# A change to a kernel

A Trainium2 kernel in Tile. Each change is traced through the code before it is run; then its result is given, and at the end why.

## The inputs

From the reference program:

~~~python
D_MODEL = 1024
BATCH = 1
SEQ = 512
DEPTH = 1
N_META = 16
BLOCK = 128
META_PAD = BLOCK - N_META
RET_HEADS = 4
RET_DK = D_MODEL // 8
RET_DV = D_MODEL // 4
DIFF_HEADS = 8
DIFF_HD = D_MODEL // 16
DIFF_VD = 2 * DIFF_HD
CONV_WIDTH = D_MODEL
CONV_K = 3
N_BRANCH = 3
BRANCH_W = D_MODEL
D_FF = 4 * D_MODEL
EPS = 1e-6
NEG_INF = -1e30
IN_WIDTHS = (RET_HEADS * RET_DK, RET_HEADS * RET_DK, RET_HEADS * RET_DV, RET_HEADS * RET_DV,
             2 * DIFF_HEADS * DIFF_HD, 2 * DIFF_HEADS * DIFF_HD, DIFF_HEADS * DIFF_VD,
             CONV_WIDTH, CONV_WIDTH, CONV_WIDTH, N_BRANCH * D_MODEL)
D_IN = sum(IN_WIDTHS)
CHUNK = 64
Q_BLOCK = 128
SB_HEADS = 8
SB_HEAD_DIM = 64
GLA_HEADS = 4
GLA_HEAD_DK = 128
GLA_HEAD_DV = 256
GATE_RANK = 16
GATE_TAU = 16.0
D_FF_2 = 2816
CONV_W = 3
N_BRANCHES = 2
SB_WIDTH = SB_HEADS * SB_HEAD_DIM
GLA_K_WIDTH = GLA_HEADS * GLA_HEAD_DK
GLA_V_WIDTH = GLA_HEADS * GLA_HEAD_DV
_drawn_inputs = setup_inputs
def setup_inputs(seed=0):
    out = dict(first_inputs(seed))
    for name, value in second_inputs(seed + 1).items():
        if name != "x":
            out[name + "_2"] = value
    return out
def setup_inputs(seed=0):
    import zlib
    import numpy as np
    out = dict(_drawn_inputs(seed))
    spreads = {}
    factors = {'diff_subln_w': 4.377,
     'gla_head_norm_2': 5.211,
     'norm_mix_post_2': 3.504,
     'norm_ffn_pre_2': 3.202,
     'conv_b_2': 5.115,
     'norm_ffn_post_2': 4.911}
    for name, (base, spread) in spreads.items():
        noise = np.random.default_rng([zlib.crc32(name.encode()), seed]).standard_normal(out[name].shape)
        drawn = base * np.exp(spread * noise) if base else spread * noise
        out[name] = __import__('jax').numpy.asarray(drawn.astype(out[name].dtype))
    for name, factor in factors.items():
        out[name] = (out[name] * factor).astype(out[name].dtype)
    return out
~~~

## The kernel

This version passes the check below. Parts that the changes do not touch are left out, as marked.

~~~python
import math
from collections import deque
from contextlib import ExitStack
import numpy as np
import concourse.bass as bass
import concourse.tile as tile
from concourse import mybir
from concourse._compat import with_exitstack
F32 = mybir.dt.float32
F32R = mybir.dt.float32r
U32 = mybir.dt.uint32
AF = mybir.ActivationFunctionType
ALU = mybir.AluOpType
P = 128
DM = 1024
SEQ = 512
META = 16
LT = META + SEQ
EPS = 1e-6
NCH = DM // P
DFF2 = 2816
NF2 = DFF2 // P
LAM_INIT = 0.8 - 0.6 * math.exp(0.0)
DIFF_HD = 64
_VECS = [("norm1", 8), ("norm2", 8), ("final", 8), ("conv", 24), ("subln", 1),
# ... lines 26 to 31 left out
NV = _o
_SLABS = [("rq", 2), ("rk", 2), ("rv", 4), ("rg", 4), ("dq", 4), ("dk", 4), ("dv", 4),
# ... lines 34 to 42 left out
NSLAB = _o
LW = 7 * 64 + P
_CONSTS = [("ident", P), ("ret", 4 * LT), ("dist", LT), ("tri", P),
# ... lines 46 to 50 left out
NC_ = _o
# ... lines 52 to 54 left out
XR = [(META, SEQ)]
NBIG = 16
NSTK = 6
NATT = 7
NROW = 6
NBLK = 5
JO = [0, 512, 896, 1152]
@with_exitstack
def hybrid_then_sb_gla_kernel(ctx, tc, xT, meta2T, vecs, lamv, consts, wlr, wgk, slabs, yT):
    nc = tc.nc
    V, S, G = nc.vector, nc.scalar, nc.gpsimd
    class InOrder:
        def matmul(self, *a, **k):
            return tc.keep_in_program_order(nc.tensor.matmul(*a, **k))
        def transpose(self, *a, **k):
            return tc.keep_in_program_order(nc.tensor.transpose(*a, **k))
    T = InOrder()
    PSUM = bass.MemoryType.PSUM
    cp = ctx.enter_context(tc.tile_pool(name="cp", bufs=1))
    wp = ctx.enter_context(tc.tile_pool(name="wp", bufs=2))
    bigp = ctx.enter_context(tc.tile_pool(name="bigp", bufs=1))
    sp = ctx.enter_context(tc.tile_pool(name="sp", bufs=2))
    pmm = ctx.enter_context(tc.tile_pool(name="pmm", bufs=2, space=PSUM))
    plg = ctx.enter_context(tc.tile_pool(name="plg", bufs=2, space=PSUM))
    pms = ctx.enter_context(tc.tile_pool(name="pms", bufs=2, space=PSUM))
    dramp = ctx.enter_context(tc.tile_pool(name="dramp", bufs=1, space=bass.MemoryType.DRAM))
    n_ = [0]
    def nm(s):
        n_[0] += 1
        return f"{s}_{n_[0]}"
    def big(dt=F32):
        return bigp.tile([P, 2, LT], dt, tag="big", name=nm("big"), bufs=NBIG)
    def stk(dt=F32):
        return bigp.tile([P, 2, LT], dt, tag="stk", name=nm("stk"), bufs=NSTK)
    def att(dt=F32):
        return bigp.tile([P, 2, LT], dt, tag="att", name=nm("att"), bufs=NATT)
    def flat(t, n):
        return t.rearrange("p a n -> p (a n)")[:, :n]
    def flat2(t):
        return [t[:, :LT], t[:, LT:2 * LT]]
    def row(name, n=LT, dt=F32):
        return sp.tile([P, LT], dt, tag="row", name=nm(name), bufs=NROW)[:, :n]
    def blk(name, dt=F32):
        return sp.tile([P, 1376], dt, tag="blk", name=nm(name), bufs=NBLK)
    def small(shape, tag, bufs=2):
        return sp.tile(shape, F32, tag=tag, name=nm(tag), bufs=bufs)
    def mm():
        return pmm.tile([P, 512], F32, tag="mm", name=nm("mm"))
    def lg():
        return plg.tile([P, 2, 512], F32, tag="lg", name=nm("lg"))
    def ms():
        return pms.tile([P, 512], F32, tag="ms", name=nm("ms"))
    wide, halves = [False], deque()
    def bank():
        if not wide[0]:
            return mm()
        if not halves:
            halves.extend((mm(), ms()))
        return halves.popleft()
    def widen(on):
        wide[0] = on
        halves.clear()
    def mul(eng, out, a, b):
        eng.tensor_tensor(out=out, in0=a, in1=b, op=ALU.mult)
    def add(eng, out, a, b):
        eng.tensor_tensor(out=out, in0=a, in1=b, op=ALU.add)
    def two(ap):
        return ap.rearrange("p (a n) -> p a n", a=2)
    S.preload_act_table_set("natural_log_exp_and_others")
    class Act:
        def __init__(self, n=4):
            self.hi = [big(F32R) for _ in range(n)]
            self.lo = [big(F32R) for _ in range(n)]
        def __call__(self, kc):
            return self.hi[kc // 2][:, kc % 2, :], self.lo[kc // 2][:, kc % 2, :]
    def split(t, hi, lo):
        S.copy(hi, t)
        V.tensor_tensor(out=lo, in0=t, in1=hi.bitcast(F32), op=ALU.subtract)
    def split_w(t, w, hi, lo):
        S.activation(hi, t, AF.Copy, scale=w)
        V.scalar_tensor_tensor(lo, t, w, hi.bitcast(F32), op0=ALU.mult, op1=ALU.subtract)
    def load(src, kc, cols):
        n = kc * cols
        raw = wp.tile([P, 1024], F32, tag="raw", name=nm("raw"), bufs=2)
        hi = wp.tile([P, 1024], F32R, tag="whi", name=nm("whi"), bufs=3)
        lo = wp.tile([P, 1024], F32R, tag="wlo", name=nm("wlo"), bufs=3)
        nc.sync.dma_start(raw[:, :n], src)
        S.copy(hi[:, :n], raw[:, :n])
        V.tensor_tensor(out=lo[:, :n], in0=raw[:, :n], in1=hi[:, :n].bitcast(F32), op=ALU.subtract)
        return (hi[:, :n].rearrange("p (k c) -> p k c", k=kc), lo[:, :n].rearrange("p (k c) -> p k c", k=kc))
    def piece(name, i, kc=8, cols=P):
        return load(slabs[2 * SOFF[name] + i, :, :kc * cols], kc, cols)
# ... lines 147 to 160 left out
    def late(ws, act, ranges):
        todo = [(w, bank(), s, n) for w in ws for s, n in ranges]
        kcn = ws[0][0].shape[1]
        for kcs in (range(kcn - 1), (kcn - 1,)):
            for (wh, wl), p, s, n in todo:
                for kc in kcs:
                    ah, al = act(kc)
                    T.matmul(p[:, :n], wh[:, kc, :], ah[:, s:s + n], start=kc == 0, stop=False)
                    T.matmul(p[:, :n], wh[:, kc, :], al[:, s:s + n], start=False, stop=False)
                    T.matmul(p[:, :n], wl[:, kc, :], ah[:, s:s + n], start=False, stop=kc == kcn - 1)
        return [p[:, :n] for _, p, s, n in todo]
    def prods(name, first, act, s, n, kc=8):
        yield from late([piece(name, first, kc=kc), piece(name, first + 1, kc=kc)], act, [(s, n)])
        for c in range(2, NCH):
            yield prod(piece(name, first + c, kc=kc), act, s, n)
    def run(parts):
        while True:
            try:
                next(parts)
            except StopIteration as e:
                return e.value
    def prod(w, act, s, n, j=0):
        return run(prod_parts(w, act, s, n, j))
    work = deque()
    def fill(n):
        while n > 0 and work:
            try:
                next(work[0])
                n -= 1
            except StopIteration:
                work.popleft()
    def share(n, i, k):
        fill(n * (i + 1) // k - n * i // k)
    def projT(w, act, ranges, j=0):
        for s, n in ranges:
            yield prod(w, act, s, n, j), s, n
    def rsqrt(out, ms_):
        S.activation(out, ms_, AF.Ln, bias=epsc)
        S.activation(out, out, AF.Exp, scale=-0.5)
    def sigmoid(out, t):
        S.activation(out, t, AF.Exp, scale=-1.0)
        S.activation(out, out, AF.Ln, bias=1.0)
        S.activation(out, out, AF.Exp, scale=-1.0)
    class Ssq:
        def __init__(self, n):
            self.acc, self.n, self.first = row("ssq"), n, True
        def add(self, t, scale=1.0, eng=None):
            if self.first:
                S.activation(self.acc[:, :self.n], t, AF.Square, scale=scale)
                self.first = False
            else:
                sq = row("sq", self.n)
                S.activation(sq, t, AF.Square, scale=scale)
                add(eng or V, self.acc[:, :self.n], self.acc[:, :self.n], sq)
        def mean(self, s, n):
            ps = ms()
            T.matmul(ps[:, :n], ones_dm, self.acc[:, s:s + n], start=True, stop=True)
            return ps[:, :n]
    def pr(t, c):
        return t[c // 2][:, c % 2, :]
    def xs(t, c):
        return t[c // 2][:, c % 2, META:]
    def rtile(name):
        return cp.tile([P, LT], F32, tag="rstd", name=name, bufs=2)
    xin = [att() for _ in range(4)]
    vec = cp.tile([P, NV], F32, tag="vec", name="vec")
    nc.sync.dma_start(vec, vecs)
    first = []
    for k in range(2):
        first.append([wp.tile([P, 1024], dt, tag=tag, name=nm(tag), bufs=bufs)
                      for dt, tag, bufs in ((F32, "raw", 2), (F32R, "whi", 3), (F32R, "wlo", 3))])
    def load_x(c):
        nc.sync.dma_start(pr(xin, c), xT[:, c, :])
        split_w(pr(xin, c), vcol("norm1", c), *h1(c))
    def load_half(k, half):
        raw, hi, lo = (t[:, 512 * half:512 * half + 512] for t in first[k])
        nc.sync.dma_start(raw, slabs[2 * SOFF["cc"] + k, :, 512 * half:512 * half + 512])
        split(raw, hi, lo)
    def vcol(name, i=0):
        o = VOFF[name] + i
        return vec[:, o:o + 1]
    ones_dm = cp.tile([P, P], F32, tag="ones_dm", name="ones_dm")
    G.memset(ones_dm, 1.0 / DM)
    ones_eps = cp.tile([P, P], F32, tag="ones_eps", name="ones_eps")
    G.memset(ones_eps, EPS / DM)
    eps2c = cp.tile([P, 1], F32, tag="eps2c", name="eps2c")
    G.memset(eps2c, EPS * EPS)
    ones_vd = cp.tile([P, P], F32, tag="ones_vd", name="ones_vd")
    G.memset(ones_vd, 1.0 / P)
    epsc = cp.tile([P, 1], F32, tag="epsc", name="epsc")
# ... lines 251 to 270 left out
    def stats1():
        psq = lg()
        for a in range(2):
            T.matmul(psq[:, a, :264], ones_dm, sq1.acc[:, 264 * a:264 * a + 264], start=True, stop=True)
        rsqrt(two(R1), psq[:, :, :264])
        mul(V, R1s, R1, R1)
    def const(name, tag=None):
        o, w = COFF[name]
        t = cp.tile([P, w], F32, tag="c_" + (tag or name), name="c_" + name)
        nc.sync.dma_start(t, consts[:, o:o + w])
        return t
    convA = Act()
    widen(True)
    for j in range(4):
# ... lines 285 to 302 left out
        for k in range(2):
# ... lines 304 to 306 left out
            if j == 0:
                if k == 0:
                    stats1()
                mul(V, u[:, W0:], u[:, W0:], R1s[:, W0:])
            V.tensor_scalar_mul(y, u[:, 14:14 + SEQ], vcol("conv", c))
            V.scalar_tensor_tensor(y, u[:, 15:15 + SEQ], vcol("conv", 8 + c), y, op0=ALU.mult, op1=ALU.add)
            V.scalar_tensor_tensor(y, u[:, 16:16 + SEQ], vcol("conv", 16 + c), y, op0=ALU.mult, op1=ALU.add)
            mul(G, y, y, R1[:, META:])
        for k in range(2):
# ... lines 316 to 333 left out
    neglam = cp.tile([P, 1], F32, tag="neglam", name="neglam")
    lv4 = lv.rearrange("p (a d) -> p a d", a=4)
    mul(V, lprod, lv4[:, 0::2, :], lv4[:, 1::2, :])
    V.reduce_sum(lsum, lprod, axis=mybir.AxisListType.X)
    S.activation(lsum, lsum, AF.Exp)
    V.tensor_scalar(neglam, lsum[:, 1:2], lsum[:, 0:1], -LAM_INIT, op0=ALU.subtract, op1=ALU.add)
    subw = cp.tile([P, 1], F32, tag="subw", name="subw")
    S.mul(subw, vcol("subln"), 1.0 - LAM_INIT)
    dacc = [dramp.tile([P, LT], F32, tag=f"dacc{i}", name=f"dacc{i}") for i in range(NCH)]
    dgate = [dramp.tile([P, LT], F32, tag=f"dgate{i}", name=f"dgate{i}") for i in range(2 * NCH)]
    def q_stack(t, s0):
        qA = stk(F32R)
        for m in range(2):
            own, other = slice(64 * m, 64 * m + 64), slice(64 - 64 * m, 128 - 64 * m)
            S.copy(qA[own, m, s0:], t[own, s0:])
            V.tensor_tensor(out=qA[other, m, s0:], in0=t[own, s0:], in1=qA[own, m, s0:].bitcast(F32), op=ALU.subtract)
        return qA
    def k_stack(t):
        kH, kL = stk(F32R), row("klo", LT, F32R)
        for m in range(2):
            own, other = slice(64 * m, 64 * m + 64), slice(64 - 64 * m, 128 - 64 * m)
            S.copy(kH[own, m, :], t[own])
            V.tensor_tensor(out=kL[own], in0=t[own], in1=kH[own, m, :].bitcast(F32), op=ALU.subtract)
            S.copy(kH[other, m, :], t[own])
        return kH, kL
    def qk_parts(out, name, c, act, R, ranges, scale=None):
        w = piece(name, c)
        for s, n in ranges:
            ps = yield from prod_parts(w, act, s, n)
            if scale is None:
                mul(V, out[:, s:s + n], ps, R[:, s:s + n])
            else:
                V.scalar_tensor_tensor(out[:, s:s + n], ps, scale, R[:, s:s + n], op0=ALU.mult, op1=ALU.mult)
            yield
    def branch_parts(c, bname, act, dst):
        a = row("a", SEQ)
        ps = yield from prod_parts(piece(bname, c), act, META, SEQ)
        S.copy(a, ps)
        nc.sync.dma_start(dst[:, META:], a)
        yield
# ... lines 374 to 391 left out
    def gates_beside(n):
        work.extend(gate_parts(*gates.popleft()) for _ in range(n))
    def meta_stack(rows, t, low):
        S.copy(rows[:META], t)
        S.copy(rows[96 - low:96 - low + META], t)
        V.tensor_tensor(out=rows[low:low + META], in0=t, in1=rows[:META].bitcast(F32), op=ALU.subtract)
# ... lines 398 to 446 left out
    def ret_values(h, b):
# ... lines 448 to 461 left out
        rsqrt(rs, mv[:, 1:2])
        V.tensor_scalar(hd["out"][:, b, :], po, mv[:, 0:1], rs, op0=ALU.subtract, op1=ALU.mult)
    def ret_out_parts(h):
        rn = rets.pop(h)["out"]
# ... lines 466 to 481 left out
    def diff_parts(c):
# ... lines 483 to 489 left out
        vm = hd["vm"] = sp.tile([P, P], F32R, tag="qp", name=nm("vm"), bufs=3)
# ... lines 491 to 499 left out
        pt = ms()
        T.transpose(pt[:META, :P], tv[:, :META], ident)
        G.memset(vm.bitcast(F32), 0.0)
        meta_stack(vm, pt[:META, :P], 32)
        yield from parts
        hd["kH"], hd["kL"] = k_stack(t)
        heads[c] = hd
    def diff_logits(c, qb, m, st):
        hd = heads[c]
        if qb == 0 and m == 0:
            hd["tab"], hd["mt"] = row("dtab"), small([P, 4, META], "mt")
            S.mul(hd["tab"], dist, 2.0 ** (2 - c))
        nk = META + P * (qb + 1)
        q0 = META + P * qb
        if m == 0:
            st["p"], st["sm"] = att(), small([P, 4], "sm", 4)
        t, sm = st["p"][:, m, :], st["sm"]
        rows = slice(64 * m, 64 * m + 64)
        lt = lg()
        if nk <= 512:
            parts = [(lt[:, 0, :nk], 0, nk)]
            src, dst, dt = lt[:, 0, :nk], t[:, :nk], hd["tab"][:, 384 - P * qb:]
        else:
            parts = [(lt[:, 0, :264], 0, 264), (lt[:, 1, :264], 264, 264)]
            src, dst, dt = lt[:, :, :264], two(t), two(hd["tab"])
        for o, k0, kn in parts:
            T.matmul(o, hd["q"][:, m, q0:q0 + P], hd["kH"][:, m, k0:k0 + kn], start=True, stop=False)
            T.matmul(o, hd["q"][rows, m, q0:q0 + P], hd["kL"][rows, k0:k0 + kn], start=False, stop=True)
        V.tensor_tensor_reduce(dst, src, dt, scale=-0.125, scalar=3.0e38, op0=ALU.add, op1=ALU.min,
                               accum_out=sm[:, m:m + 1])
        S.activation(t[:, :nk], t[:, :nk], AF.Exp, bias=sm[:, m:m + 1], scale=-1.0, accum_out=sm[:, 2 + m:3 + m])
        if m == 1:
            t0 = st["p"][:, 0, :]
            V.reciprocal(sm[:, 2:4], sm[:, 2:4])
            mul(V, sm[:, 3:4], sm[:, 3:4], neglam)
            V.tensor_scalar_mul(t[:, :nk], t[:, :nk], sm[:, 3:4])
            V.scalar_tensor_tensor(t0[:, :nk], t0[:, :nk], sm[:, 2:3], t[:, :nk], op0=ALU.mult, op1=ALU.add)
            G.tensor_copy(hd["mt"][:, qb, :], t0[:, :META])
    def diff_transpose(c, qb, st):
        hd, prob = heads[c], st["p"][:, 0, :]
        if qb == 0:
            hd["aT"] = [blk("aT", F32R), blk("aT", F32R)]
        pt = ms()
        for j in range(qb + 1):
            T.transpose(pt[:, P * j:P * (j + 1)], prob[:, META + P * j:META + P * (j + 1)], ident)
        for j in range(0, qb + 1, 2):
            n = min(2, qb + 1 - j)
            o, step = JO[j] + P * (qb - j), 384 if j == 0 else P
            hi, lo = (t[:, o:o + 2 * step].rearrange("p (j q) -> p j q", j=2)[:, :n, :P] for t in hd["aT"])
            split(pt[:, P * j:P * (j + n)].rearrange("p (j q) -> p j q", j=n), hi, lo)
    def diff_meta(c):
        hd = heads[c]
        pt = ms()
        for qb in range(4):
            T.transpose(pt[:META, P * qb:P * (qb + 1)], hd["mt"][:, qb, :], ident)
        am = att(F32R)[:, 0, :SEQ]
        G.memset(am[:96].bitcast(F32), 0.0)
        meta_stack(am, pt[:META, :], 64)
        hd["am"] = am
    def diff_values(c):
        hd = heads[c]
        pa = hd["pa"] = ms()
        T.matmul(pa, hd["vm"][:96], hd["am"][:96], start=True, stop=False)
        for j in range(4):
            w, o = slice(JO[j], JO[j] + SEQ - P * j), pa[:, P * j:]
            T.matmul(o, hd["v"][:, 0, j], hd["aT"][0][:, w], start=False, stop=False)
            T.matmul(o, hd["v"][:, 0, j], hd["aT"][1][:, w], start=False, stop=False)
            T.matmul(o, hd["v"][:, 1, j], hd["aT"][0][:, w], start=False, stop=j == 3)
        fin = hd["fin"] = att()
        S.activation(fin[:, 0, :SEQ], pa, AF.Square)
    def diff_norm(c):
        hd = heads.pop(c)
        pa, sq, y = hd["pa"], hd["fin"][:, 0, :SEQ], hd["fin"][:, 1, :SEQ]
        pn = ms()
        T.matmul(pn, ones_vd, sq, start=True, stop=True)
        rsqrt(sq, pn)
        V.scalar_tensor_tensor(y, pa, subw, sq, op0=ALU.mult, op1=ALU.mult)
        hi, lo = diffA(c)
        split(y, hi[:, META:], lo[:, META:])
    run(ret_parts(0))
    for h in range(4):
        if h < 3:
            work.append(ret_parts(h + 1))
        if h == 0:
            work.extend(branch_parts(c, "wb2", convA, dacc[c]) for c in range(NCH))
        else:
            work.append(ret_out_parts(h - 1))
            gates_beside((0, 2, 2, 4)[h])
        if h == 3:
            work.append(diff_parts(0))
        n = (24, 16, 16, 18)[h]
        todo = [(ret_weights, 0), (ret_weights, 1)] + [(ret_values, b) for b in range(4)]
        for i, (f, x) in enumerate(todo):
            f(h, x)
            share(n, i, len(todo))
        fill(100)
    work.append(ret_out_parts(3))
    fill(1)
    ahead = {}
    for m in range(2):
        diff_logits(0, 0, m, ahead)
        fill(1)
    for c in range(NCH):
        n = 0
        if c + 1 < NCH:
            work.append(diff_parts(c + 1))
            n += 6
        if c == 0:
            work.extend(branch_parts(i, "wb0", retA, dgate[NCH + i]) for i in range(NCH))
            n += 17
        else:
            gates_beside(2 if c < 7 else 4)
            n += 4 if c < 7 else 8
        for qb in range(4):
            cur, ahead = ahead, {}
            nxt = (c, qb + 1) if qb < 3 else (c + 1, 0)
            while nxt[0] < NCH and nxt[0] not in heads:
                fill(1)
            if nxt[0] < NCH:
                diff_logits(*nxt, 0, ahead)
            share(n - 3 * (c == 7), 2 * qb, 8)
            if nxt[0] < NCH:
                diff_logits(*nxt, 1, ahead)
            if qb == 0 and c > 0:
                diff_values(c - 1)
            diff_transpose(c, qb, cur)
            share(n - 3 * (c == 7), 2 * qb + 1, 8)
            if qb == 0 and c > 0:
                diff_norm(c - 1)
        fill(100 if c + 1 < NCH else 1)
        diff_meta(c)
    fill(1)
    diff_values(NCH - 1)
    fill(1)
    diff_norm(NCH - 1)
    fill(100)
    widen(True)
    mA = Act()
    pss = prods("wb1", 0, diffA, META, SEQ)
    for c in range(NCH):
        g, a = row("g", SEQ), row("a", SEQ)
        nc.sync.dma_start(g, dgate[c][:, META:])
        nc.sync.dma_start(a, dacc[c][:, META:])
        mul(V, g, g, next(pss))
        add(V, g, g, a)
        hi, lo = mA(c)
        split(g, hi[:, META:], lo[:, META:])
    x2 = [stk() for _ in range(4)]
    for c in range(NCH):
        nc.sync.dma_start(xs(x2, c), xT[:, c, META:])
    h2 = Act()
    sq2 = Ssq(SEQ)
    for c, ps in enumerate(prods("wo1", 0, mA, META, SEQ)):
        a = xs(x2, c)
        add(V, a, a, ps)
        hi, lo = h2(c)
        split_w(a, vcol("norm2", c), hi[:, META:], lo[:, META:])
        sq2.add(a)
    Rf = rtile("Rf")[:, :SEQ]
    wfm = cp.tile([P, NCH], F32, tag="wfm", name="wfm")
    mul(V, wfm, vec[:, VOFF["final"]:VOFF["final"] + NCH], vec[:, VOFF["mixpre"]:VOFF["mixpre"] + NCH])
    meta2 = row("meta2", NCH * META).rearrange("p (c n) -> p c n", c=NCH)
    for sl in range(4):
        uA = Act()
        for f in range(8):
            (ps, s, n), = projT(piece("up1", 8 * sl + f), h2, XR)
            if sl == 0 and f == 0:
                rsqrt(Rf, sq2.mean(0, SEQ))
            r = row("r", SEQ)
            S.activation(r, ps, AF.Relu)
            mul(V, r, r, Rf)
            S.activation(r, r, AF.Square)
            hi, lo = uA(f)
            split(r, hi[:, META:], lo[:, META:])
        if sl == 3:
            hn = Act()
            nc.sync.dma_start(meta2, meta2T)
            sqx, sqf = Ssq(SEQ), Ssq(LT)
        for c, ps in enumerate(prods("dn1", 8 * sl, uA, META, SEQ)):
            a = xs(x2, c)
            add(V, a, a, ps)
            if sl == 3:
                hi, lo = hn(c)
                split_w(a, wfm[:, c:c + 1], hi[:, META:], lo[:, META:])
                split_w(meta2[:, c, :], vcol("mixpre", c), hi[:, :META], lo[:, :META])
                sqx.add(a)
                if c == 0:
                    S.activation(sqf.acc[:, META:], a, AF.Square, scale=vcol("final", c))
                    S.activation(sqf.acc[:, :META], meta2[:, c, :], AF.Square)
                else:
                    sq = row("sq")
                    S.activation(sq[:, META:], a, AF.Square, scale=vcol("final", c))
                    S.activation(sq[:, :META], meta2[:, c, :], AF.Square)
                    add(V, sqf.acc, sqf.acc, sq)
    keep = [dramp.tile([P, SEQ], F32, tag=f"keep{i}", name=f"keep{i}") for i in range(16)]
    def final_norm():
        r1 = row("r1", SEQ)
        rsqrt(r1, sqx.mean(0, SEQ))
        for c in range(NCH):
            a = xs(x2, c)
            V.scalar_tensor_tensor(a, a, vcol("final", c), r1, op0=ALU.mult, op1=ALU.mult)
            nc.sync.dma_start(keep[c], a)
    def cload(dst, name, w):
        o, _ = COFF[name]
        nc.sync.dma_start(dst, consts[:, o:o + w])
    KB = [(P * i, P) for i in range(4)] + [(SEQ, META)]
    R2 = rtile("R2")
    def stats2():
        fm = lg()
        for a in range(2):
            T.matmul(fm[:, a, :264], ones_dm, sqf.acc[:, 264 * a:264 * a + 264], start=True, stop=False)
            f = META if a == 0 else 0
            T.matmul(fm[:, a, f:264], ones_eps, sqx.acc[:, 264 * a + f - META:264 * a + 264 - META], start=False, stop=True)
        S.activation(R2[:, :META], fm[:, 0, :META], AF.Ln, bias=epsc)
        S.activation(R2[:, META:264], fm[:, 0, META:264], AF.Ln, bias=eps2c)
        S.activation(R2[:, 264:], fm[:, 1, :264], AF.Ln, bias=eps2c)
        S.activation(R2, R2, AF.Exp, scale=-0.5)
    lrw = load(wlr, 8, P)
    lr = row("lr")
    G.memset(lr, 1.0)
    for ps, (s, n) in zip(late([lrw], hn, H528), H528):
        S.copy(lr[:16, s:s + n], ps[:16, :])
    stats2()
    mul(V, lr[:16], lr[:16], R2[:16])
    wgks = row("wgk", 512)
    nc.sync.dma_start(wgks[:17, :], wgk)
    final_norm()
    mall_t, lmask_t = stk(F32R), stk()
    lmask = flat(lmask_t, LW)
    cload(lmask, "lmask", LW)
    tmp = flat(att(), 8 * P)
    cload(tmp, "mall", 8 * P)
    S.copy(flat(mall_t, 8 * P), tmp)
    mall = flat(mall_t, 8 * P).rearrange("p (l t) -> p l t", l=8)
    tri = cp.tile([P, P], F32R, tag="tri", name="tri")
    tmp = row("tri", P)
    cload(tmp, "tri", P)
    S.copy(tri, tmp)
    negones = cp.tile([P, P], F32R, tag="negones", name="negones")
    S.activation(negones, ones_vd, AF.Copy, scale=-float(P))
    glA = Act()
    gla, gsd = {}, {}
    def gla_parts(h):
        hd = {}
        qk = stk()
        hd["q"], hd["k"] = qk[:, 0, :], qk[:, 1, :]
        v = hd["v"] = blk("v")[:, :1280].rearrange("p (t f) -> p t f", t=5)
        vt = [row("vt"), row("vt")]
        for k in range(2):
            yield from qk_parts(vt[k], "gv", 2 * h + k, hn, R2, H528)
        for k, (name, scale) in enumerate((("gq", P ** -0.5), ("gk", None))):
            parts = qk_parts(hd[name[1]], name, h, hn, R2, H528, scale)
            yield next(parts)
            tokens_first(v, vt[k], k)
            yield from parts
        gla[h] = hd
    def tokens_first(v, vt, k):
        pt = ms()
        for t in range(4):
            T.transpose(pt[:, P * t:P * (t + 1)], vt[:, P * t:P * (t + 1)], ident)
        S.copy(v[:, :4, P * k:P * (k + 1)], pt.rearrange("p (t f) -> p t f", t=4))
        pt = ms()
        T.transpose(pt[:META, :P], vt[:, SEQ:], ident)
        S.copy(v[:META, 4, P * k:P * (k + 1)], pt[:META, :P])
    def gla_gates(h):
        ga = flat(att(), 640).rearrange("p (t d) -> p t d", t=5)
        gs = gsd[h] = blk("gs", F32R)[:, :1280].rearrange("p (a t d) -> p a t d", a=2, t=5)
        pg, pg2 = ms(), ms()
        for i, (s, n) in enumerate(KB):
            o = pg[:n, P * i:P * (i + 1)] if i < 4 else pg2[:n, :P]
            T.matmul(o, lr[:17, s:s + n], wgks[:17, P * h:P * (h + 1)], start=True, stop=True)
        for src, dst in ((pg.rearrange("p (t d) -> p t d", t=4), ga[:, :4, :]), (pg2[:META, :P], ga[:META, 4, :])):
            S.activation(dst, src, AF.Abs)
            S.activation(dst, dst, AF.Exp, scale=-1.0)
            S.activation(dst, dst, AF.Ln, bias=1.0)
            V.scalar_tensor_tensor(dst, src, 0.0, dst, op0=ALU.min, op1=ALU.subtract)
        split(ga[:, :4, :], gs[:, 0, :4, :], gs[:, 1, :4, :])
        split(ga[:META, 4, :], gs[:META, 0, 4, :], gs[:META, 1, 4, :])
    def gla_decays(h, i):
        hd = gla[h]
        s, n = KB[i]
        ghi, glo_ = gsd[h][:n, 0, i, :], gsd[h][:n, 1, i, :]
        qc, kc_ = hd["q"][:, s:s + n], hd["k"][:, s:s + n]
        F, aq, ak = (flat(att(), 1024).rearrange("p (l t) -> p l t", l=8) for _ in range(3))
        qp, dl = small([P, P], "qp", 3), small([P, 1], "dl", 3)
        pe = lg()
        if n == P:
            for b in range(2):
                src = mall[:, 4 * b:4 * b + 4, :]
                T.matmul(pe[:, b, :], ghi, src, start=True, stop=False)
                T.matmul(pe[:, b, :], glo_, src, start=False, stop=True)
            S.activation(F, pe.rearrange("p b (l t) -> p (b l) t", l=4), AF.Exp)
            mul(V, aq[:, :7], F[:, :7], qc.unsqueeze(1).to_broadcast([P, 7, P]))
            mul(G, ak[:, :4], F[:, :4], kc_.unsqueeze(1).to_broadcast([P, 4, P]))
            mul(V, ak[:, 4:], F[:, 4:], kc_.unsqueeze(1).to_broadcast([P, 4, P]))
            mul(V, qp[:, :64], F[:, 7, :64], qc[:, :64])
            V.tensor_scalar_mul(qp[:, 64:], aq[:, 0, 64:], F[:, 7, 63:64])
            G.tensor_scalar_mul(ak[:, 7, :64], ak[:, 0, :64], F[:, 0, P - 1:P])
            mul(V, dl, F[:, 7, 63:64], F[:, 0, P - 1:P])
        else:
            pev = pe[:, 0, :5 * n].rearrange("p (l t) -> p l t", l=5)
            T.matmul(pev, ghi, mall[:n, 3:8, :n], start=True, stop=False)
            T.matmul(pev, glo_, mall[:n, 3:8, :n], start=False, stop=True)
            S.activation(F[:, 3:8, :n], pev, AF.Exp)
            mul(V, aq[:, 3:7, :n], F[:, 3:7, :n], qc.unsqueeze(1).to_broadcast([P, 4, n]))
            mul(V, ak[:, 3:7, :n], F[:, 3:7, :n], kc_.unsqueeze(1).to_broadcast([P, 4, n]))
            mul(V, qp[:, :n], F[:, 7, :n], qc)
        hd[i] = aq, ak, qp, dl
    def gla_weights(h, i):
        hd = gla[h]
        s, n = KB[i]
        aq, ak, qp, dl = hd.pop(i)
        pl = lg()
        def later(ap, l):
            w = 64 >> l
            return ap.rearrange("p (b two w) -> p b two w", two=2, w=w)[:, :, 1, :]
        def packed(ap, l):
            return ap[:n, 64 * l:64 * l + n // 2].rearrange("p (b w) -> p b w", w=64 >> l)
        lvs = list(range(7)) if n == P else [3, 4, 5, 6]
        for l in lvs:
            T.matmul(packed(pl[:, 0, :], l), ak[:, l, :n], later(aq[:, l, :n], l), start=True, stop=True)
        T.matmul(pl[:n, 1, :n], hd["k"][:, s:s + n], hd["q"][:, s:s + n], start=True, stop=True)
        at_ = small([P, P], "at")
        G.memset(at_, 0.0)
        for l in lvs:
            V.copy_predicated(later(at_[:n, :n], l), packed(lmask, l).bitcast(U32), packed(pl[:, 0, :], l))
        V.copy_predicated(at_[:n, :n], lmask[:n, 448:448 + n].bitcast(U32), pl[:n, 1, :n])
        kn_ = None
        if n == P:
            pk = ms()
            T.transpose(pk[:, :P], ak[:, 7, :], ident)
            kn_ = small([P, P], "kn")
            S.copy(kn_, pk[:, :P])
        hd[i] = at_, kn_, qp, dl
    def gla_values(h, i):
        hd = gla[h]
        s, n = KB[i]
        at_, kn_, qp, dl = hd.pop(i)
        v, on = hd["v"], hd["on"]
        po = ms()
        if i > 0:
            T.matmul(po[:n, :256], qp[:, :n], hd["state"], start=True, stop=False)
        T.matmul(po[:n, :256], at_[:n, :n], v[:n, i, :], start=i == 0, stop=True)
        ss = small([P, 2], "ss")
        S.activation(on[:n, i, :], po[:n, :256], AF.Square, accum_out=ss[:n, 0:1])
        S.activation(ss[:n, 1:2], ss[:n, 0:1], AF.Ln, bias=epsc[:n], scale=1.0 / 256)
        S.activation(ss[:n, 1:2], ss[:n, 1:2], AF.Exp, scale=-0.5)
        S.activation(on[:n, i, :], po[:n, :256], AF.Copy, scale=ss[:n, 1:2])
        if n == P:
            pst = ms()
            T.matmul(pst[:, :256], kn_, v[:, i, :], start=True, stop=True)
            nst = small([P, 256], "state")
            if i == 0:
                S.copy(nst, pst[:, :256])
            else:
                V.scalar_tensor_tensor(nst, hd["state"], dl, pst[:, :256], op0=ALU.mult, op1=ALU.add)
            hd["state"] = nst
    def gla_out_parts(h):
        on = gla.pop(h)["on"]
        for k in range(2):
            c = 2 * h + k
            y, sg = row("y"), row("sg")
            yield from qk_parts(y, "gr", c, hn, R2, H514)
            sigmoid(sg[:, W0:], y[:, W0:])
            mul(G, y[:, W0:], y[:, W0:], sg[:, W0:])
            pt = lg()
            for i, (s, n) in enumerate(KB):
                dst = pt[:, 0, s:s + n] if i < 4 else pt[:, 1, :n]
                T.transpose(dst, on[:n, i, P * k:P * (k + 1)], ident[:n, :n])
            for a, b, src in ((W0, SEQ, pt[:, 0, W0:]), (SEQ, LT, pt[:, 1, :META])):
                V.scalar_tensor_tensor(y[:, a:b], src, vcol("ghn", k), y[:, a:b], op0=ALU.mult, op1=ALU.mult)
            hi, lo = glA(c)
            split(y[:, W0:], hi[:, W0:], lo[:, W0:])
    sbA = Act(2)
    sb = {}
    vsb = {}
    def sb_v_parts(i):
        v = vsb[i] = blk("v")[:, :1280].rearrange("p (t f) -> p t f", t=5)
        vt = [row("vt"), row("vt")]
        yield from qk_parts(vt[0], "sbv", 2 * i, hn, R2, H528)
        parts = qk_parts(vt[1], "sbv", 2 * i + 1, hn, R2, H528)
        yield next(parts)
        tokens_first(v, vt[0], 0)
        yield from parts
        yield
        tokens_first(v, vt[1], 1)
    def sb_qk_parts(g):
        hd = {"acc": [None, None]}
        t = row("qk")
        yield from qk_parts(t, "sbq", g, hn, R2, H528, 0.125)
        hd["q"] = q_stack(t, 0)
        t = row("qk")
        yield from qk_parts(t, "sbk", g, hn, R2, H528)
        hd["kH"], hd["kL"] = k_stack(t)
        sb[g] = hd
    WO = [832, 432, 160, 16, 0]
    def cuts(N):
        return [(0, 264), (264, 264)] if N > 512 else [(0, N)]
    def sb_logits(g, kb, maps):
        hd = sb[g]
        s0, kn = KB[kb]
# ... lines 901 to 911 left out
        def maps_of(ap):
            return two(ap) if nm_ == 2 or N > 512 else ap
        W = nm_ * N
# ... lines 915 to 918 left out
        S.activation(maps_of(lt), z, AF.Abs)
        S.activation(lt, lt, AF.Exp, scale=-1.0)
        S.activation(lt, lt, AF.Ln, bias=1.0)
        if kn < P:
            G.memset(st, 0.0)
        V.scalar_tensor_tensor(maps_of(st[:kn]), z, 0.0, maps_of(lt), op0=ALU.max, op1=ALU.add)
        V.scalar_tensor_tensor(maps_of(ls), z, 0.0, maps_of(lt), op0=ALU.min, op1=ALU.subtract)
# ... lines 926 to 980 left out
    def glo_parts(c):
        a = row("a")
        w = piece("glo", c)
        for s, n in H514:
            ps = yield from prod_parts(w, glA, s, n)
            S.copy(a[:, s:s + n], ps)
            yield
        nc.sync.dma_start(dacc[c][:, W0:], a[:, W0:])
    def gate2_parts(c, name):
        a = row("gt")
        yield from qk_parts(a, name, c, hn, R2, H514)
        sigmoid(a[:, W0:], a[:, W0:])
        if name == "m1":
            b = row("a")
            nc.sync.dma_start(b[:, W0:], dacc[c][:, W0:])
            mul(G, a[:, W0:], a[:, W0:], b[:, W0:])
            nc.sync.dma_start(dacc[c][:, W0:], a[:, W0:])
        else:
            nc.sync.dma_start(dgate[NCH + c][:, W0:], a[:, W0:])
    def upto(parts):
        while parts in work:
            fill(1)
    gates = deque((c, n) for n in ("m0", "m1") for c in range(NCH))
    def gates_beside(n):
        work.extend(gate2_parts(*gates.popleft()) for _ in range(n))
# ... lines 1006 to 1066 left out
    def merge(c):
        gt, a = merged[c]
        add(G if c < NCH - 1 else V, gt[:, W0:], gt[:, W0:], a[:, W0:])
        hi, lo = m2(c)
        split(gt[:, W0:], hi[:, W0:], lo[:, W0:])
# ... lines 1072 to 1090 left out
    def mix_prod(w, c, i):
        mix_of(prod(w, m2, *H514[i]), c, i)
    def mix_of(ps, c, i):
        s, n = H514[i]
        a = pr(mix, c)[:, s:s + n]
        S.activation(a, ps, AF.Copy, scale=vcol("mixpost", c))
        sqm[i].add(ps, eng=G if i == 0 or c != 4 else V)
    def mix_norm(i):
        r3 = row("r3", H514[i][1])
        rsqrt(r3, sqm[i].mean(0, H514[i][1]))
        return r3
    def mix_chain(c, i, r3):
        s, n = H514[i]
        a, b = pr(mix, c)[:, s:s + n], pr(hb, c)[:, s:s + n]
        mul(V, a, a, r3)
        add(G if i == 0 or c in (1, 3, 5) else V, b, b, a)
        hi, lo = hf(c)
        split_w(b, vcol("ffnpre", c), hi[:, s:s + n], lo[:, s:s + n])
        sqh[i].add(b, eng=G)
    def stats4(i):
        s, n = H514[i]
        rsqrt(R4[:, s:s + n], sqh[i].mean(0, n))
# ... lines 1113 to 1127 left out
    def tail_conv(u, y, f):
        V.tensor_scalar(y, u[:, 14:14 + SEQ], vcol("conv2", f), vcol("convb2", f), op0=ALU.mult, op1=ALU.add)
        V.scalar_tensor_tensor(y, u[:, 15:15 + SEQ], vcol("conv2", 22 + f), y, op0=ALU.mult, op1=ALU.add)
        V.scalar_tensor_tensor(y, u[:, 16:16 + SEQ], vcol("conv2", 44 + f), y, op0=ALU.mult, op1=ALU.add)
        S.activation(y, y, AF.Gelu_apprx_tanh)
        mul(G, y, y, R4[:, META:])
    u4 = flat2(blk("u")) + flat2(blk("u"))
    def up(f, w, i):
        s, n = H514[i]
        ps = prod(w, hf, s, n)
        return lambda: mul(V, u4[f][:, s:s + n], ps, R4[:, s:s + n])
# ... lines 1139 to 1199 left out
    HX = [(META, 256), (META + 256, 256)]
    sqe = [Ssq(n) for _, n in HX]
    tc.keep_in_program_order(S.preload_act_table_set("natural_log_exp_and_others"))
    def out_prod(w, c, i):
        out_of(prod(w, aA, *HX[i]), c, i)
    def out_of(ps, c, i):
        s, n = HX[i]
        a = pr(facc, c)[:, s:s + n]
        add(V, a, a, ps)
        sqe[i].add(a)
    def out_norm(i):
        r5 = row("r5", HX[i][1])
        rsqrt(r5, sqe[i].mean(0, HX[i][1]))
        return r5
    def out_chain(c, i, r5):
        s, n = HX[i]
        a = pr(facc, c)[:, s:s + n]
        V.scalar_tensor_tensor(a, a, vcol("ffnpost", c), r5, op0=ALU.mult, op1=ALU.mult)
        add(G if c % 2 else V, a, a, pr(hb, c)[:, s:s + n])
        if c % 2:
            nc.sync.dma_start(yT[:, c - 1:c + 1, s - META:s - META + n], facc[c // 2][:, :, s:s + n])
# ... lines 1221 to 1237 left out
def _cols(a):
    a = np.asarray(a, np.float32)
    return np.ascontiguousarray(a.reshape(-1, P).T)
def _slab(w):
    k, n = w.shape
    return w.reshape(k // 1024, 8, P, n // P, P).transpose(0, 3, 2, 1, 4).reshape(-1, P, 1024)
def _slabn(w):
    k, n = w.shape
    return w.reshape(k // 512, 4, P, n // 256, 256).transpose(3, 0, 2, 1, 4).reshape(-1, P, 1024)
def _tokT(a):
    return np.ascontiguousarray(a.T.reshape(NCH, P, -1).transpose(1, 0, 2))
# ... lines 1249 to 1275 left out
def _arrange(i):
# ... lines 1277 to 1308 left out
    slabs = np.concatenate([pieces[k] for k, _ in _SLABS], 0)
    v = {"norm1": f["norm1_w"][0], "norm2": f["norm2_w"][0], "final": f["final_norm_w"],
         "conv": f["conv_w"][0], "subln": f["diff_subln_w"][0], "mixpre": f["norm_mix_pre_2"][0],
         "mixpost": f["norm_mix_post_2"][0], "ffnpre": f["norm_ffn_pre_2"][0],
# ... lines 1313 to 1322 left out
def kernel(**inputs):
    import concourse.bacc as bacc
    from concourse.bass_utils import run_bass_kernel_spmd
    arrays = {k: np.ascontiguousarray(a) for k, a in _arrange(inputs).items()}
    nc = bacc.Bacc("TRN2", target_bir_lowering=False, num_devices=1)
    args = [nc.dram_tensor(k, a.shape, mybir.dt.from_np(a.dtype), kind="ExternalInput").ap() for k, a in arrays.items()]
    out = nc.dram_tensor("out_0_dram", (P, NCH, SEQ), F32, kind="ExternalOutput").ap()
    with tile.TileContext(nc) as tc:
        hybrid_then_sb_gla_kernel(tc, *args, out)
    r = run_bass_kernel_spmd(nc, [arrays], core_ids=[0])
    y = np.asarray(r.results[0]["out_0_dram"])
    return np.ascontiguousarray(y.transpose(2, 1, 0).reshape(1, SEQ, DM))
~~~

## The check

Each version is built for the chip and then run in the instruction-level simulator with its race detector on. The run must end, and the outputs must be finite and agree with the reference within bounds. A version can fail by a data race, a semaphore race, a deadlock, NaN or inf, wrong values, a read of memory that it has not written, or a refusal by the build. The simulator fills memory that was never written with NaN and refuses most reads of bytes that still belong to an earlier tile. Tile gives a tile its slot at its first write; tiles of one tag take their slots in the order in which the code first writes them, while other ready work may be reordered; a deadlock over slots is found when the kernel is built.

## Change 1, to the kernel above

~~~diff
--- before.py
+++ after.py
@@ -697,7 +697,11 @@
         rsqrt(r1, sqx.mean(0, SEQ))
         for c in range(NCH):
             a = xs(x2, c)
-            V.scalar_tensor_tensor(a, a, vcol("final", c), r1, op0=ALU.mult, op1=ALU.mult)
+            if c % 2:
+                S.activation(a, a, AF.Copy, scale=vcol("final", c))
+                mul(G, a, a, r1)
+            else:
+                V.scalar_tensor_tensor(a, a, vcol("final", c), r1, op0=ALU.mult, op1=ALU.mult)
             nc.sync.dma_start(keep[c], a)
     def cload(dst, name, w):
         o, _ = COFF[name]
~~~

### Trace

1. The diff has one hunk, in `final_norm`. For odd `c` (1, 3, 5, 7) the fused vector instruction becomes `S.activation(a, a, AF.Copy, scale=vcol("final", c))`, then `mul(G, a, a, r1)`. Even `c` is unchanged. Buffers touched: `a = xs(x2, c)`, which is `x2[c // 2][:, c % 2, META:]`, shape [128, 512] F32 in SBUF; the [P,1] column of `vec`; `r1`, a `row` tile cut to 512. No new tile, tag, PSUM bank or DRAM tile appears.

2. Operand legality of the ScalarE instruction. In and out are F32 SBUF, and scale is a [P,1] F32 AP from `vec`. The same form is already present: `S.activation(hi, t, AF.Copy, scale=w)` in `split_w`, where `w` is `vcol("norm2", c)`, and `S.activation(a, ps, AF.Copy, scale=vcol("mixpost", c))` in `mix_of`, with F32 output. No bias is passed, as in those. The Trainium skill states that ACTIVATE computes func(scale*in + bias) with scale as an immediate or a per-partition pointer. In-place use is one-to-one per element, as in `S.activation(r, r, AF.Square)`. Legal.

3. Operand legality of the GpSimd instruction. `mul(G, a, a, r1)` expands to `tensor_tensor(out=a, in0=a, in1=r1, op=mult)`. Does any operand lie in PSUM, which GpSimd cannot reach? `x2` comes from `stk()` in `bigp`, `r1` from `row` in `sp`; neither pool has `space=PSUM`. Shapes are [128, 512] each. Both SBUF. Closed by `r1 = row("r1", SEQ)`.

4. Values. Old: (a * w) * r1. New: a * w rounded to fp32, then times r1. For c = 1: the column is `VOFF["final"] + 1`; c = 7: + 7, within the width of 8 from `("final", 8)`. AF.Copy has no table approximation of consequence; the Trainium skill lists copy as filler in every set and ACT as fp32 inside. Is the active set a worry? Copy is already used between Ln and Exp instructions throughout, for example in `load` and `split`. The product is the same to rounding, so the values hold.

5. Who else reads `a`, and when? Before `final_norm`, in the `sl == 3` loop, `split_w(a, wfm[:, c:c + 1], ...)`, `sqx.add(a)` and the `sqf` Square read x2. These come earlier in program order; the in-place write by ScalarE rather than VectorE therefore meets WAR edges against VectorE's `split_w` half and RAW against `add(V, a, a, ps)`. With the old code the writer was VectorE and the readers partly ScalarE, so the edges were cross-engine too. Tile derives these from tile accesses and emits the waits, so ordering does not rest on queue order.

6. New chain for c = 1: ScalarE writes `a`, GpSimd reads and writes `a`, the sync DMA reads `a` into `keep[1]`. Each link is a recorded access on the `x2[0]` tile. Could the c = 0 and c = 1 halves of the same tile be confused? They are columns META..LT of planes 0 and 1, disjoint bytes; at worst an extra edge arises. Both halves are written before: `nc.sync.dma_start(xs(x2, c), xT[:, c, META:])`. Meta columns are never read by `xs`.

7. GpSimd neighbours. Does GpSimd read partitions another Q7 core wrote? All operands cover the same 128 partitions in elementwise form, so each core works on its own 16. The preceding `G.memset(lr, 1.0)` touches another tile. VectorE with two SBUF inputs merely contends for the shared port, a matter of speed.

8. Slots and deadlock. `r1` takes one of the six "row" slots at `rsqrt(r1, ...)`; its last reader was VectorE at c = 7 and is now GpSimd at c = 7. Afterwards `tmp = row("tri", P)` and `vt` rows are first written in code order. Live rows at that time: the `sqx` and `sqf` accumulators, `meta2`, `lr`, `wgks`, `r1`. That is six, but `sqf.acc` and `meta2` have no later reader printed after `stats2`, and `sqx.acc` none after `sqx.mean`. `r1` was already allocated in this order, and its release now waits on GpSimd, whose work depends only on ScalarE, x2 and r1.

9. Could that wait form a cycle? The stk slots: x2 takes four of six, and `mall_t, lmask_t` take two; later `qk = stk()` needs an x2 slot, released after the `keep` DMAs. Those DMAs await GpSimd's multiplications, which have nothing after them as a prerequisite. ScalarE's four copies sit before `S.copy(flat(mall_t, 8 * P), tmp)` in code order and need only `vec` and `a`. Nothing earlier depends on a later tile, so no cycle arises.

10. Does the unseen code rescale x2 again? Readers of `keep[c]` lie in omitted lines; they read the DRAM copies, whose contents are the same product. The write to `keep[c]` remains in place.

11. Weighing: no fault found. The riskiest new access is GpSimd's in-place read and write of `a` between the ScalarE write and the sync DMA; it closes on `nc.sync.dma_start(keep[c], a)` following on the same tracked tile. The forecast is a pass, with a residual chance from slot scheduling in unseen lines.

Verdict before the run: it passes the check (chance of passing: 95 in 100).

### Result

The version passed the check.

## Why change 1 passed

A near version was refused by the build:

~~~text
ValueError: I-10297: Engine Pool is invalid for TensorScalarPtr instruction. Must be DVE. A scalar_tensor_tensor runs only on the Vector engine (DVE), and the compiler refuses the program. Use nc.vector.scalar_tensor_tensor
  line 1331, in kernel: hybrid_then_sb_gla_kernel(tc, *args, out)
  line 726, in hybrid_then_sb_gla_kernel: final_norm()
  line 700, in final_norm: (G if c % 2 else V).scalar_tensor_tensor(a, a, vcol("final", c), r1, op0=ALU.mult, op1=ALU.mult)
~~~

From that version to this one:

~~~diff
--- before.py
+++ after.py
@@ -698,5 +698,9 @@
         for c in range(NCH):
             a = xs(x2, c)
-            (G if c % 2 else V).scalar_tensor_tensor(a, a, vcol("final", c), r1, op0=ALU.mult, op1=ALU.mult)
+            if c % 2:
+                S.activation(a, a, AF.Copy, scale=vcol("final", c))
+                mul(G, a, a, r1)
+            else:
+                V.scalar_tensor_tensor(a, a, vcol("final", c), r1, op0=ALU.mult, op1=ALU.mult)
             nc.sync.dma_start(keep[c], a)
     def cload(dst, name, w):
~~~

The change could most easily have broken on which engine may run which instruction. The near version issued `(G if c % 2 else V).scalar_tensor_tensor(...)`, and the build refused it: "Engine Pool is invalid for TensorScalarPtr instruction. Must be DVE". That rule comes from the message.

The passing version keeps the fused form on `V` for even `c` only. For odd `c` it splits the work: `S.activation(a, a, AF.Copy, scale=vcol("final", c))` applies the per-partition weight on ScalarE, and `mul(G, a, a, r1)` is a plain `tensor_tensor` on GpSimd, a form the kernel already uses in `mul(G, y, y, R1[:, META:])`. Both its operands are SBUF tiles, from `stk()` and `row`, so GpSimd's lack of PSUM access does not matter.

The value is still a times weight times `r1`, in the same order. The three steps, ScalarE write, GpSimd in-place multiply and `nc.sync.dma_start(keep[c], a)`, all act on the tile behind `a`, so Tile orders them with semaphores. The GpSimd multiply reads only what ScalarE and earlier engines wrote, with every operand on the same 128 partitions, so no core needs another core's part of a preceding Pool result.

The trace in hindsight. The forecast was right. Steps 2 and 3 decided it: the ScalarE form is in use elsewhere, and `mul(G, a, a, r1)` expands to a `tensor_tensor` with both inputs in SBUF.

One false statement is in step 9: "those DMAs await GpSimd's multiplications". Only the four odd `c` do; the even four await `V.scalar_tensor_tensor`. The conclusion stands.

Step 8 says `sqf.acc` and `meta2` have "no later reader printed after `stats2`"; that holds for the printed lines, but its slot argument partly rests on omitted ones. Step 10 leans on omitted readers of `keep`. The pass settles the build-time slot doubt of steps 8 and 9, and the simulated values; a chip run is not run.

To carry over. When a fused VectorE instruction is moved to relieve that engine, check each replacement instruction's form against its engine: `scalar_tensor_tensor` is refused on GpSimd, while a ScalarE scaled Copy followed by a GpSimd `tensor_tensor` with `op=mult` on F32 SBUF tiles, every operand on the same 128 partitions, builds.
